# A change to a kernel

A Trainium2 kernel in Tile. Each change is traced through the code before it is run; then its result is given, and at the end why.

## The inputs

From the reference program:

~~~python
D_MODEL = 1024
BATCH = 1
SEQ = 256
DEPTH = 1
HG_HEADS = 4
HG_KDIM = 128
HG_VDIM = 128
HG_KWIDTH = HG_HEADS * HG_KDIM
HG_WIDTH = HG_HEADS * HG_VDIM
DA_HEADS = 4
DA_HEAD_DIM = 64
DA_WIDTH = DA_HEADS * 2 * DA_HEAD_DIM
MIX_WIDTH = HG_WIDTH + DA_WIDTH
IN_SIZES = (HG_KWIDTH, HG_KWIDTH, HG_WIDTH, HG_WIDTH, DA_WIDTH, DA_WIDTH, DA_WIDTH)
IN_WIDTH = sum(IN_SIZES)
D_FF = -(-8 * D_MODEL // (3 * 256)) * 256
CHUNK = 64
Q_BLOCK = 128
EPS = 1e-6
N_MOD = 6
GLA_HEADS = 4
GLA_DK = 128
GLA_DV = 256
GLA_QK = GLA_HEADS * GLA_DK
GLA_V = GLA_HEADS * GLA_DV
GLA_GATE_RANK = 16
GLA_GATE_TEMP = 16.0
RET_HEADS = 4
RET_DK = 256
RET_DV = 512
RET_QK = RET_HEADS * RET_DK
RET_V = RET_HEADS * RET_DV
ROPE_BASE = 10000.0
IN_SPLITS = (GLA_QK, GLA_QK, GLA_V, GLA_V, GLA_GATE_RANK, RET_QK, RET_QK, RET_V, RET_V, D_MODEL, D_MODEL)
D_IN = sum(IN_SPLITS)
N_GROUPS = 4
EXPERTS_PER_GROUP = 8
N_EXPERTS = N_GROUPS * EXPERTS_PER_GROUP
TOP_K_IN_GROUP = 2
EXPERT_HIDDEN = 512
def setup_inputs(seed=0):
    out = dict(first_inputs(seed))
    for name, value in second_inputs(seed + 1).items():
        if name != "x":
            out[name + "_2"] = value
    return out
def setup_inputs(seed=0):
    import zlib
    import numpy as np
    out = dict(_drawn_inputs(seed))
    spreads = {}
    factors = {'hgrn_gnorm_w': 3.169,
     'diff_lambda_k1': 5.668,
     'diff_lambda_q2': 5.68,
     'diff_subln_w': 7.13,
     'norm2_w': 5.772,
     'gla_norm_w_2': 11.398,
     'ret_norm_w_2': 11.847,
     'router_group_b_2': 9.086,
     'norm_ffn_w_2': 3.438,
     'router_expert_b_2': 8.0}
    for name, (base, spread) in spreads.items():
        noise = np.random.default_rng([zlib.crc32(name.encode()), seed]).standard_normal(out[name].shape)
        drawn = base * np.exp(spread * noise) if base else spread * noise
        out[name] = __import__('jax').numpy.asarray(drawn.astype(out[name].dtype))
    for name, factor in factors.items():
        out[name] = (out[name] * factor).astype(out[name].dtype)
    return out
~~~

## The kernel

This version passes the check below. Parts that the changes do not touch are left out, as marked.

~~~python
from contextlib import ExitStack
import concourse.bass as bass
import concourse.tile as tile
from concourse import mybir
from concourse._compat import with_exitstack
F32 = mybir.dt.float32
F32R = mybir.dt.float32r
I32 = mybir.dt.int32
AF = mybir.ActivationFunctionType
ALU = mybir.AluOpType
AX = mybir.AxisListType
PSUM = bass.MemoryType.PSUM
# ... lines 13 to 26 left out
C_THETA = C_REV + 36
C_RES = C_THETA + 4
# ... lines 29 to 57 left out
class XT:
    def __init__(self):
        self.h, self.l = [], []
    def add(self, h, l):
        self.h.append(h)
        self.l.append(l)
class Net:
    def __init__(self, ctx, tc, t, out, cap=64, dbg=None):
# ... lines 66 to 68 left out
        self.const = ent(tc.tile_pool(name="const", bufs=1))
        self.small = ent(tc.tile_pool(name="small", bufs=1))
        self.ps = ent(tc.tile_pool(name="ps", bufs=8, space=PSUM))
        self.st = ent(tc.tile_pool(name="st", bufs=NST))
    def dump(self, name, ap):
        if name in self.dbg:
            self.nc.gpsimd.dma_start(self.dbg[name], ap)
    def psum(self):
        return self.ps.tile([128, 512], F32, name="acc")[:, :]
    def w4(self, dt=F32, n=1024):
        return self.p4.tile([128, n], dt, name="w4", tag="w4")[:, :]
# ... lines 80 to 86 left out
        t = self.st.tile([128, 2048], F32, name="stage", tag="stage")
# ... lines 88 to 90 left out
    def split_w(self, src, shape):
# ... lines 92 to 99 left out
        hv, lv = h[:, :n].rearrange(pat, **kw), l[:, :n].rearrange(pat, **kw)
# ... lines 101 to 115 left out
        for _ in range(n):
# ... lines 117 to 121 left out
    def drain(self, g=None):
        while self.bg if g is None else g in self.bg:
            self.pump()
    def unit_b(self, st, x, c0, nk, outs, first, last, rot=False):
# ... lines 126 to 130 left out
        for f, o in enumerate(outs):
            for c in range(nk):
                ws = slice(c * 256 + f * 128, c * 256 + (f + 1) * 128)
                nc.tensor.matmul(o, h[:, ws], x.h[c0 + c], start=first and c == 0, stop=False)
                nc.tensor.matmul(o, h[:, ws], x.l[c0 + c], start=False, stop=False)
                nc.tensor.matmul(o, l[:, ws], x.h[c0 + c], start=False, stop=last and c == nk - 1)
    def load_b(self, w, col):
        return self.load(w[:, col:col + 256].rearrange("(c p) n -> p c n", p=128), 8, 256)
    def proj_b(self, w, col, ncol, x, cb, rot=False, rate=1):
        for u in range(ncol // 256):
            st = self.load_b(w, col + 256 * u)
            p = self.psum()
            self.unit_b(st, x, 0, 8, (p[:, :256], p[:, 256:]), True, True, rot)
            cb(u, p)
            self.pump(rate)
    def proj_a(self, w, col, x, cb, rate=1):
        nc = self.nc
        p = [self.psum(), self.psum()]
        for u in range(2):
            st = self.load(w[u * 512:(u + 1) * 512, col:col + 512].rearrange("(c p) n -> p c n", p=128), 4, 512)
            h, l = self.split_w(st, (4, 512))
            for j in range(4):
                c = u * 4 + j
                hs, ls = h[:, j * 512:(j + 1) * 512], l[:, j * 512:(j + 1) * 512]
                for t in range(2):
                    xh, xl = x.h[c][:, t * 128:(t + 1) * 128], x.l[c][:, t * 128:(t + 1) * 128]
                    nc.tensor.matmul(p[t], xh, hs, start=c == 0, stop=False)
                    nc.tensor.matmul(p[t], xh, ls, start=False, stop=False)
                    nc.tensor.matmul(p[t], xl, hs, start=False, stop=c == 7)
            if not u:
                self.pump(rate)
        for t in range(2):
            cb(t, p[t])
        self.pump(rate)
# ... lines 165 to 180 stand in the diff
            st = self.load(w[g * 128:(g + 2) * 128, :].rearrange("(c p) n -> p c n", p=128), 2, 1024)
            h, l = self.split_w(st, (2, 1024))
# ... lines 183 to 194 stand in the diff
        v, r = self.sm(w), self.sm(w)
        nc.vector.tensor_scalar(v, ss, 1.0 / n, EPS, op0=ALU.mult, op1=ALU.add)
        nc.gpsimd.tensor_tensor(r, v, self.neghalf[:, :w], op=ALU.pow)
        return r
# ... lines 199 to 204 left out
    def mean_eps(self, ss, mul=None):
# ... lines 206 to 210 left out
        nc.vector.tensor_scalar(v, v, 1.0 / D, EPS, op0=ALU.mult, op1=ALU.add)
# ... lines 212 to 218 left out
    def norm_rows(self, h):
        xn = []
        for t in range(2):
            j = self.w4()
            r = self.row_rstd(h[t], j)
# ... lines 224 to 238 stand in the diff
                pi = p[:, i * 256:(i + 1) * 256]
                if shift is None:
                    nc.scalar.activation(x.h[k], pi, AF.Copy, scale=scale(k))
                    nc.vector.scalar_tensor_tensor(x.l[k], pi, scale(k), x.h[k].bitcast(F32), op0=ALU.mult, op1=ALU.subtract)
                else:
                    ui = u[:, i * 256:(i + 1) * 256]
                    nc.scalar.activation(x.h[k], pi, AF.Identity, scale=scale(k), bias=shift(k))
                    nc.vector.tensor_scalar(ui, pi, scale(k), shift(k), op0=ALU.mult, op1=ALU.add)
                    nc.vector.tensor_sub(x.l[k], ui, x.h[k].bitcast(F32))
        return x
    def bcast_row(self, ap, n, dt=F32):
        return bass.AP(tensor=ap.tensor, offset=ap.offset, ap=[[0, 128], [1, n]])
    def setup(self):
        nc, t = self.nc, self.t
        cst = self.const.tile([128, C_RES], F32, name="cst")
        self.cst = cst
        rows = [("c", 0, 8), ("b_ada", 0, 16), ("b_ada", 3072, 16), ("norm1_w", 0, 8), ("norm2_w", 0, 8),
                ("hgrn_lb_logits", 0, 8), ("hgrn_gnorm_w", 0, 1), ("diff_subln_w", 0, 1), ("norm_mix_w_2", 0, 8),
                ("gla_gk_bias_2", 0, 4), ("gla_norm_w_2", 0, 2), ("ret_norm_w_2", 0, 16)]
        n = sum(r for _, _, r in rows)
        rt = self.w2()[:n, :128]
# ... lines 260 to 269 stand in the diff
        self.neghalf = self.const.tile([128, 16], F32, name="neghalf")
        nc.vector.memset(self.neghalf, -0.5)
        self.scanm = self.const.tile([128, 1024], F32, name="scanm")
        nc.gpsimd.memset(self.scanm, 1.0)
        nc.gpsimd.memset(self.scanm.rearrange("p (b i) -> p b i", i=64)[:, :, 0:1], 0.0)
        p = self.psum()
# ... lines 276 to 287 stand in the diff
        nc = self.nc
        s = self.sm(8)
        nc.scalar.activation(s, self.c("c", 0, 8), AF.Silu)
        self.spad = self.const.tile([128, 8, 32], F32, name="spad")
        nc.vector.memset(self.spad, 0.0)
        nc.vector.tensor_copy(self.spad[:, :, 0:1], s[:, :, None])
        self.modc = self.const.tile([128, 4, 8], F32, name="modc")
        self.modn = {}
    def gate_tile(self, part):
        g = self.w4()
        a = self.t["b_ada"]
        self.nc.sync.dma_start(g, bass.AP(tensor=a.tensor, offset=a.offset + part * 1024, ap=[[0, 128], [1, 1024]]))
        self.modn[part] = g
    def ada(self, part):
        nc, t = self.nc, self.t
# ... lines 303 to 308 stand in the diff
            p = self.psum()
            for k in range(2):
                st = self.load(t["w_ada"][0, k * 512:(k + 1) * 512, c0:c0 + 512].rearrange("(c p) n -> p c n", p=128), 4, 512)
                for j in range(4):
                    nc.tensor.matmul(p[32 * j:32 * (j + 1), :], self.spad[:, 4 * k + j, :], st[:, j, :],
# ... lines 314 to 329 stand in the diff
        at = [self.w2() for _ in range(2)]
        out += at
        for a in at:
            nc.gpsimd.memset(a, 0.0)
        gk, gq = self.w4(), self.w4()
        b64 = f(b, 64)
        nc.vector.tensor_sub(f(gk, 64), b64, b64[:, :, 63:64].to_broadcast([128, 16, 64]))
        nc.scalar.activation(gk, gk, AF.Exp, scale=-es)
        nc.scalar.activation(gq, b, AF.Exp, scale=es)
        eb = self.sm(16)
        nc.scalar.activation(eb, b64[:, :, 63], AF.Exp, scale=es)
        nc.vector.tensor_mul(gk, gk, k)
        yield
# ... lines 343 to 345 left out
        for h in range(4):
            nc.vector.tensor_scalar(sx[:, h * 64:(h + 1) * 64], g3(gk, h, 0), eb[:, h * 4 + 1:h * 4 + 2], None, op0=ALU.mult)
            nc.vector.tensor_scalar(sx[:, 256 + h * 64:256 + (h + 1) * 64], g3(gq, h, 3), eb[:, h * 4 + 2:h * 4 + 3], None, op0=ALU.mult)
        yield
        for i in range(2):
            p = self.psum()
# ... lines 352 to 355 left out
        p = self.psum()
        for h in range(4):
            for c, qs in enumerate((g3(gq, h, 2), sx[:, 256 + h * 64:256 + (h + 1) * 64])):
                for half, ks in enumerate((sx[:, h * 64:(h + 1) * 64], g3(gk, h, 1))):
                    nc.tensor.matmul(p[half * 64:(half + 1) * 64, h * 128 + c * 64:h * 128 + (c + 1) * 64], ks, qs,
                                     start=True, stop=True, tile_position=(0, 64 * half))
        atx = self.w2()
        nc.scalar.activation(atx, p, AF.Copy)
        out.append(atx)
        yield
        def factors(m):
            if not m:
                return None
            d = self.w4()
            bm = f(b, 2 * m)
            nc.vector.tensor_sub(f(d, 2 * m), bm, bm[:, :, m - 1:m].to_broadcast([128, 512 // m, 2 * m]))
            lo, hi = f(d, 2 * m)[:, :, :m], f(d, 2 * m)[:, :, m:]
            nc.scalar.activation(lo, lo, AF.Exp, scale=-es)
            nc.scalar.activation(hi, hi, AF.Exp, scale=es)
            nc.vector.tensor_mul(lo, lo, f(k, 2 * m)[:, :, :m])
            nc.vector.tensor_mul(hi, hi, f(q, 2 * m)[:, :, m:])
            return d
        d = factors(LEVELS[0])
        yield
        for n, m in enumerate(LEVELS):
            nxt = factors(LEVELS[n + 1]) if n + 1 < len(LEVELS) else None
            w = 64 if m else 128
            mask = self.cst[:, C_MASK + n * 64:C_MASK + n * 64 + w].bitcast(I32)
            p = None
            for i in range(2):
                if p is None or not m:
                    p = self.psum()
                for h in range(4):
                    o = i * 256 + h * 64 if m else h * 128
                    for half in range(2):
                        s0 = h * 256 + i * 128 + half * 64
# ... lines 392 to 397 left out
                        nc.tensor.matmul(p[half * 64:(half + 1) * 64, o:o + w], left, right, start=True, stop=True,
                                         tile_position=(0, 64 * half))
# ... lines 400 to 408 left out
            yield
    def cumsum(self, la):
        b = self.w4()
        self.nc.vector.tensor_tensor_scan(b, self.scanm, la, 0.0, op0=ALU.mult, op1=ALU.add)
        return b
    def apply_scores(self, at, atx, i, h, o, v):
        nc = self.nc
        s = slice(h * 128, (h + 1) * 128)
# ... lines 417 to 423 stand in the diff
        ss = self.sm(nh)
        for b, p in enumerate(ps):
            sq = self.w2()
# ... lines 427 to 432 stand in the diff
                nc.vector.tensor_mul(y.rearrange("p (h v) -> p h v", h=per), p.rearrange("p (h v) -> p h v", h=per),
                                     r[:, b * per:(b + 1) * per, None].to_broadcast([128, per, dv]))
            else:
                for h in range(per):
# ... lines 437 to 443 stand in the diff
        p = self.psum()
        for j in range(4):
            nc.tensor.transpose(p[:, j * 128:(j + 1) * 128], y[:, j * 128:(j + 1) * 128], self.ident)
        v = lambda a: a.rearrange("p (c t) -> p c t", c=4)
        hi, lo = [v(a)[:, :, i * 128:(i + 1) * 128] for a in (dst.h4[c0 // 4], dst.l4[c0 // 4])]
        if n <= 2:
            for j in range(n):
                e = slice(j, 4, n)
                nc.scalar.activation(hi[:, e, :], v(p)[:, e, :], AF.Copy, scale=w[:, j:j + 1])
                nc.vector.scalar_tensor_tensor(lo[:, e, :], v(p)[:, e, :], w[:, j:j + 1], hi[:, e, :].bitcast(F32),
                                               op0=ALU.mult, op1=ALU.subtract)
        else:
            u = v(self.w2())
            nc.vector.tensor_mul(u, v(p), w[:, :, None].to_broadcast([128, 4, 128]))
            self.split_x(hi, lo, u)
    def new_xt4(self, nch):
        x = XT()
        x.h4, x.l4 = [], []
        for i in range(0, nch, 4):
            h, l = self.w4(F32R), self.w4(F32R)
            x.h4.append(h)
            x.l4.append(l)
            for j in range(4):
                x.add(h[:, j * 256:(j + 1) * 256], l[:, j * 256:(j + 1) * 256])
        return x
    def first(self):
# ... lines 470 to 473 left out
        lb = self.const.tile([128, 4], F32, name="lb")
        olb = self.const.tile([128, 4], F32, name="olb")
# ... lines 476 to 478 left out
        nc.scalar.activation(e0, e0, AF.Exp)
        nc.scalar.activation(e1, e1, AF.Exp)
        nc.vector.tensor_add(e1, e1, e0)
# ... lines 482 to 502 stand in the diff
            s = slice(i * 512, (i + 1) * 512)
            nc.scalar.activation(f[:, s], p, AF.Sigmoid)
            for j in range(2):
                hd = 2 * i + j
                s = slice(hd * 256, (hd + 1) * 256)
                nc.vector.tensor_scalar(f[:, s], f[:, s], olb[:, hd:hd + 1], lb[:, hd:hd + 1], op0=ALU.mult, op1=ALU.add)
            s = slice(i * 512, (i + 1) * 512)
            nc.vector.tensor_scalar(k[:, s], f[:, s], -1.0, 1.0, op0=ALU.mult, op1=ALU.add)
# ... lines 511 to 513 left out
        def keep(dst, scale=1.0):
            def cb(i, p):
                if scale == 1.0:
                    nc.vector.tensor_copy(dst[:, i * 512:(i + 1) * 512], p)
                else:
                    nc.vector.tensor_scalar(dst[:, i * 512:(i + 1) * 512], p, scale, None, op0=ALU.mult)
            return cb
        self.proj_b(w, 0, 512, u, keep(q))
        res = []
        v, g, mix = self.w4(), self.w4(), []
        def hgrn():
            yield from self.decay_scores(q, k, b, 1.0, res)
# ... lines 526 to 545 stand in the diff
        def attention():
            def weights(i, hd):
                n = 128 * (i + 1)
                slope = 2.0 ** (-2.0 * (hd + 1))
                s = self.w2()
                s3 = s.rearrange("p (m k) -> p m k", m=2)[:, :, :n]
                for m in range(2):
                    p = self.psum()
# ... lines 554 to 556 left out
                    nc.vector.scalar_tensor_tensor(s3[:, m, :], dist_t[:, 256 * i:256 * i + n], slope, p[:, :n],
                                                   op0=ALU.mult, op1=ALU.add)
                mx, sm = self.sm(2), self.sm(2)
                nc.vector.tensor_reduce(mx, s3, axis=AX.X, op=ALU.max, negate=True)
                for m in range(2):
                    nc.scalar.activation(s3[:, m, :], s3[:, m, :], AF.Exp, bias=mx[:, m:m + 1], accum_out=sm[:, m:m + 1])
                r = self.sm(2)
                nc.vector.reciprocal(r, sm)
                nc.vector.tensor_mul(r[:, 1:2], r[:, 1:2], nlam)
                nc.scalar.activation(s3[:, 1, :], s3[:, 1, :], AF.Copy, scale=r[:, 1:2])
                nc.vector.scalar_tensor_tensor(s3[:, 0, :], s3[:, 0, :], r[:, 0:1], s3[:, 1, :], op0=ALU.mult, op1=ALU.add)
# ... lines 568 to 570 left out
            yield
            for j, (i, hd) in enumerate(todo):
                nxt = weights(*todo[j + 1]) if j < 7 else None
                n = 128 * (i + 1)
                pt = self.psum()
                for kt in range(i + 1):
                    nc.tensor.transpose(pt[:, kt * 128:(kt + 1) * 128], s[:, kt * 128:(kt + 1) * 128], self.ident)
                nc.scalar.activation(wts[i][:, hd * n:hd * n + n], pt[:, :n], AF.Copy)
                s = nxt
                yield
# ... lines 581 to 602 stand in the diff
                y = self.w2()
# ... lines 604 to 616 stand in the diff
            sg = []
            def on_g(i, p):
                s = self.w2()
                nc.scalar.activation(s, p, AF.Silu)
                sg.append(s)
            def on_u(i, p):
                s = sg[i]
                nc.vector.tensor_mul(s, s, p)
                x = self.w4(F32R)
                self.split_x(x[:, :512], x[:, 512:], s)
                for j in range(2):
                    ff.add(x[:, j * 256:(j + 1) * 256], x[:, 512 + j * 256:512 + (j + 1) * 256])
            self.proj_b(t["w_ffn_gate"][0], g0, n, u, on_g)
            self.proj_b(t["w_ffn_up"][0], g0, n, u, on_u)
        fw = self.w4()
# ... lines 632 to 635 left out
        self.rows_a(t["w_ffn_down"][0], DFF // 128, ff, add_gated(5))
        self.dump("h2", h[0])
        self.xn = []
        for i in range(2):
            y, j = self.w4(), self.w4()
            s1 = self.square_sum(h[i], j)
            nc.vector.tensor_mul(y, h[i], fw)
            s2 = self.square_sum(y, j)
            v1 = self.mean_eps(s1)
            r1 = self.inv_sqrt(v1)
# ... lines 646 to 655 stand in the diff
        pi_ = self.w2(I32)[:, :256]
        nc.sync.dma_start(pi_, self.bcast_row(t["positions_2"], 256))
        ang = self.w2()
        a = ang[:, :256]
        nc.vector.tensor_copy(a, pi_)
        nc.vector.tensor_scalar(a, a, self.cst[:, C_THETA:C_THETA + 1], None, op0=ALU.mult)
# ... lines 662 to 664 left out
        for sh in (5, 13, 21):
            q = math.floor(rest * 2 ** sh) / 2 ** sh
            parts.append(q)
            rest -= q
        parts.append(rest)
        magic = 12582912.0
        for i, off in enumerate((0.25, 0.0)):
            kk = self.w2()
            k, x = kk[:, :256], self.trig[:, i, :]
            nc.vector.tensor_scalar(k, a, 1.0 / two_pi, off, op0=ALU.mult, op1=ALU.add)
            nc.vector.tensor_scalar(k, k, magic, None, op0=ALU.add)
            nc.vector.tensor_scalar(k, k, magic, None, op0=ALU.subtract)
            nc.vector.tensor_copy(x, a)
            for q in parts:
                nc.vector.scalar_tensor_tensor(x, k, -q, x, op0=ALU.mult, op1=ALU.add)
            if off:
                nc.vector.tensor_scalar(x, x, math.pi / 2, None, op0=ALU.add)
            nc.vector.tensor_scalar(x, x, 3.1415925, -3.1415925, op0=ALU.min, op1=ALU.max)
            nc.scalar.activation(x, x, AF.Sin)
# ... lines 684 to 690 stand in the diff
        st = self.load(w[:, 3072:3200].rearrange("(c p) n -> p c n", p=128), 8, 128)
        p = self.psum()
        wh, wl = self.split_w(st, (8, 128))
# ... lines 694 to 700 left out
        self.proj_b(w, 0, 512, u, lambda i, p: nc.scalar.activation(q[:, i * 512:(i + 1) * 512], p, AF.Copy, scale=128.0 ** -0.5))
        la = self.w4()
        for i in range(2):
            p = self.psum()
            z, e = self.w2(), self.w2()
            for j in range(2):
                hd = 2 * i + j
                nc.tensor.matmul(p[:, j * 256:(j + 1) * 256], gup[0:16, hd * 128:(hd + 1) * 128], gd[0:16, :256], start=True, stop=True)
                nc.vector.tensor_scalar(z[:, j * 256:(j + 1) * 256], p[:, j * 256:(j + 1) * 256],
                                        self.c("gla_gk_bias_2", hd), None, op0=ALU.add)
            nc.scalar.activation(e, z, AF.Abs)
            nc.scalar.activation(e, e, AF.Exp, scale=-1.0)
            nc.scalar.activation(e, e, AF.Ln, bias=1.0)
            nc.vector.scalar_tensor_tensor(la[:, i * 512:(i + 1) * 512], z, 0.0, e, op0=ALU.min, op1=ALU.subtract)
        b = self.cumsum(la)
        self.proj_b(w, 512, 512, u, lambda i, p: nc.scalar.activation(k[:, i * 512:(i + 1) * 512], p, AF.Copy))
        v = [self.w4(), self.w4()]
        gg = [self.w4(), self.w4()]
        res, ot = [], []
        def gla():
            yield from self.decay_scores(q, k, b, 1.0 / 16.0, res)
# ... lines 722 to 735 stand in the diff
                        lambda i, p, g=g: nc.scalar.activation(v[i][:, g * 512:(g + 1) * 512], p, AF.Copy))
        for g in range(2):
            self.proj_a(w, 2048 + 512 * g, u,
                        lambda i, p, g=g: nc.scalar.activation(gg[i][:, g * 512:(g + 1) * 512], p, AF.Silu))
# ... lines 740 to 742 left out
        for base in (3088, 4112):
            tiles = [self.w4(), self.w4()]
# ... lines 745 to 753 left out
            qk.append(tiles)
        ot.append(self.new_xt4(8))
        ma = [self.w4(), self.w4()]
# ... lines 757 to 761 left out
        dec_t = self.w4()
        nc.sync.dma_start(dec_t, t["cst"][:, C_DECAY:C_DECAY + 1024])
        self.drain()
        self.proj_b(t["w_branch_gla_2"][0], 0, 1024, ot[0], mul_ma)
        rv, rg, rt = [], [], self.new_xt4(16)
        def scores(hd):
            qs, ks = [x[hd // 2][:, (hd % 2) * 512:(hd % 2 + 1) * 512] for x in qk]
            dec = dec_t[:, 256 * hd:256 * (hd + 1)]
            a = self.w2()
            p = self.psum()
            for e in range(2):
                nc.tensor.matmul(p[:, :256], ks[:, e * 256:e * 256 + 128], qs[:, e * 256:(e + 1) * 256], start=e == 0, stop=e == 1)
            for e in range(2):
                nc.tensor.matmul(p[:, 256:384], ks[:, e * 256 + 128:(e + 1) * 256], qs[:, e * 256 + 128:(e + 1) * 256], start=e == 0, stop=e == 1)
# ... lines 776 to 778 left out
        def retention():
            a = scores(0)
            yield
            for hd in range(4):
                while len(rg) <= hd:
                    yield
                ys = []
                for i in range(2):
# ... lines 787 to 797 left out
                    nc.vector.tensor_scalar(y, o, mv[:, 0:1], r, op0=ALU.subtract, op1=ALU.mult)
                    nc.gpsimd.tensor_mul(y, y, rg[hd][:, i * 512:(i + 1) * 512])
                    ys.append(y)
                a = scores(hd + 1) if hd < 3 else None
                yield
                for i in range(2):
                    self.to_xt(ys[i], self.c("ret_norm_w_2", 4 * hd, 4), rt, 4 * hd, i)
                yield
        self.bg.append(retention())
        for hd in range(4):
            x = self.w4()
            self.proj_a(w, 5136 + 512 * hd, u, lambda i, p, x=x: nc.scalar.activation(x[:, i * 512:(i + 1) * 512], p, AF.Copy))
            rv.append(x)
            x = self.w4()
            self.proj_a(w, 7184 + 512 * hd, u, lambda i, p, x=x: nc.scalar.activation(x[:, i * 512:(i + 1) * 512], p, AF.Silu))
            rg.append(x)
        mb = [self.w4(), self.w4()]
        self.proj_b(w, 10256, 1024, u,
                    lambda i, p: nc.scalar.activation(mb[i // 2][:, (i % 2) * 512:(i % 2 + 1) * 512], p, AF.Sigmoid))
        self.drain()
        mt = self.new_xt4(8)
        wr = t["w_branch_ret_2"][0]
        for g in range(4):
            ps = [self.psum(), self.psum()]
            for j in range(2):
                self.unit_b(self.load_b(wr[1024 * j:1024 * (j + 1), :], 256 * g), rt, 8 * j, 8, [x[:, :256] for x in ps], j == 0, j == 1)
            for f in range(2):
                c = 2 * g + f
                s = slice((c % 4) * 256, (c % 4 + 1) * 256)
                nc.vector.tensor_mul(mb[c // 4][:, s], mb[c // 4][:, s], ps[f][:, :256])
# ... lines 828 to 832 left out
        self.rows_a(t["w_out_2"][0], 8, mt, add_h)
        self.dump("h3", h[0])
    def route(self):
        nc, t = self.nc, self.t
        h = self.h
# ... lines 838 to 844 stand in the diff
        br = mo.tile([128, 36], F32, name="br")
        nc.scalar.dma_start(br[:, 0:4], self.bcast_row(t["router_group_b_2"], 4))
        nc.scalar.dma_start(br[:, 4:36], self.bcast_row(t["router_expert_b_2"], 32))
        self.uh = [mo.tile([128, 1024], F32R, name=f"uh{i}") for i in range(2)]
        self.ul = [mo.tile([128, 1024], F32R, name=f"ul{i}") for i in range(2)]
        u = []
        for i in range(2):
            x = self.tmp.tile([128, 1024], F32, name="u3", tag="t4", bufs=3)
            r = self.row_rstd(h[i], x)
            nc.vector.scalar_tensor_tensor(x.rearrange("t (c p) -> t p c", c=8), h[i].rearrange("t (p c) -> t p c", c=8), r,
                                           fw.rearrange("t (p c) -> t p c", c=8), op0=ALU.mult, op1=ALU.mult)
            self.split_x(self.uh[i], self.ul[i], x)
            u.append(x)
        ut = self.tmp.tile([128, 2048], F32, name="ut", tag="xg")
        for c in range(0, 8, 2):
            p = self.psum()
            for j in range(2):
                for i in range(2):
                    nc.tensor.transpose(p[:, j * 256 + i * 128:j * 256 + (i + 1) * 128], u[i][:, (c + j) * 128:(c + j + 1) * 128], self.ident)
            (nc.vector.tensor_copy if c % 4 else nc.scalar.copy)(ut[:, c * 256:(c + 2) * 256], p)
        lg = mo.tile([128, 2, 36], F32, name="lg")
# ... lines 866 to 872 stand in the diff
        def tl(n):
            nb[0] += 1
            return mo.tile([128, 2, n], F32, name=f"r{nb[0]}")
        def first_max(x, n, rev):
            m, e, f = tl(1), tl(n), tl(1)
            V.tensor_reduce(m, x, axis=AX.X, op=ALU.max)
            V.tensor_tensor(e, x, m.to_broadcast([128, 2, n]), op=ALU.is_equal)
            V.tensor_mul(e, e, rev[:, None, :].to_broadcast([128, 2, n]))
            V.tensor_reduce(f, e, axis=AX.X, op=ALU.max)
            V.tensor_tensor(e, e, f.to_broadcast([128, 2, n]), op=ALU.is_equal)
            return m, e
        rev4, rev32 = self.cst[:, C_REV:C_REV + 4], self.cst[:, C_REV + 4:C_REV + 36]
# ... lines 885 to 887 left out
        V.tensor_tensor(ge, gl, gm.to_broadcast([128, 2, 4]), op=ALU.subtract)
        nc.scalar.activation(ge, ge, AF.Exp)
        V.tensor_reduce(gs, ge, axis=AX.X, op=ALU.add)
        V.reciprocal(gs, gs)
        pen, em = tl(4), tl(32)
        V.tensor_scalar(pen, goh, 1e30, -1e30, op0=ALU.mult, op1=ALU.add)
# ... lines 894 to 902 left out
        V.scalar_tensor_tensor(em2, o1, -1e30, em, op0=ALU.mult, op1=ALU.add)
# ... lines 904 to 906 left out
        nc.scalar.activation(e, e, AF.Exp)
        V.tensor_scalar(w1, e, 1.0, None, op0=ALU.add)
# ... lines 909 to 912 left out
        g2 = tl(32)
# ... lines 914 to 934 left out
        self.late = tl(32)
        V.tensor_scalar(self.late, self.rank, float(self.cap), None, op0=ALU.is_ge)
# ... lines 937 to 943 left out
        for half in range(2):
# ... lines 945 to 952 left out
    def experts(self):
        nc, t = self.nc, self.t
        h = self.h
        mo, tmp = self.mo, self.tmp
# ... lines 957 to 959 left out
        NR = 4
        for rd in range(NE // NR):
# ... lines 962 to 970 left out
            xg = tmp.tile([128, 8, NR * 64], F32, name="xg", tag="xg")
# ... lines 972 to 979 left out
            for pr in range(NR // 2):
# ... lines 981 to 994 left out
                h4 = hid.rearrange("s (p c) -> s c p", c=4)
# ... lines 996 to 1022 left out
    def overflow(self):
# ... lines 1024 to 1026 left out
        with tc.If(n > self.cap):
            with tc.tile_pool(name="ov", bufs=1) as ov:
                ut = self.tmp.tile([128, 8, 256], F32, name="ovu", tag="xg")
# ... lines 1030 to 1037 left out
                with tc.For_i(0, NE, 1) as e:
                    w = {}
                    for name, k in (("expert_w_gate_2", 8), ("expert_w_up_2", 8), ("expert_w_down_2", 4)):
                        w[name] = []
                        for half in range(2):
                            x = self.st.tile([128, 2048], F32, name="ovw", tag="stage")
                            nc.sync.dma_start(x.rearrange("p (c n) -> p c n", c=k // 2),
                                              t[name][0, bass.ds(e, 1)].rearrange("o (p c) n -> p (o c) n", c=k)[:, half * k // 2:(half + 1) * k // 2, :])
                            w[name].append(x)
                    wd = w["expert_w_down_2"]
                    gate = ov.tile([128, 2], F32, name="ovgt")
                    nc.vector.tensor_copy(gate, self.late[:, :, bass.ds(e, 1)].rearrange("p i o -> p (i o)"))
                    hid = self.tmp.tile([128, 4, 256], F32, name="ovh", tag="t4", bufs=3)
                    for f in range(4):
                        pg, pu = self.psum(), self.psum()
                        for p, name in ((pg, "expert_w_gate_2"), (pu, "expert_w_up_2")):
                            for c in range(8):
                                w4 = w[name][c // 4].rearrange("p (c m f) -> p c f m", c=4, f=4)
                                nc.tensor.matmul(p[:, :256], w4[:, c % 4, f, :], ut[:, c, :], start=c == 0, stop=c == 7)
                        nc.scalar.activation(hid[:, f, :], pg[:, :256], AF.Silu)
                        nc.vector.tensor_mul(hid[:, f, :], hid[:, f, :], pu[:, :256])
                    for i in range(2):
                        for q in range(2):
                            p = self.psum()
# ... lines 1062 to 1065 left out
                            nc.vector.scalar_tensor_tensor(h[i][:, s], p, gate[:, i:i + 1], h[i][:, s], op0=ALU.mult, op1=ALU.add)
    def finish(self):
        nc = self.nc
        fw = self.tmp.tile([128, 1024], F32, name="fwl", tag="t4", bufs=3)
        nc.scalar.dma_start(fw, self.bcast_row(self.t["norm_final_w_2"], D))
        for i in range(2):
            o = self.tmp.tile([128, 1024], F32, name="fo", tag="t4", bufs=3)
            r = self.row_rstd(self.h[i], o)
            nc.vector.scalar_tensor_tensor(o, self.h[i], r, fw, op0=ALU.mult, op1=ALU.mult)
            (nc.sync, nc.scalar)[i].dma_start(self.out[0, i * 128:(i + 1) * 128, :], o)
    def run(self):
        tc, nc, t = self.tc, self.nc, self.t
        self.h = [self.const.tile([128, 1024], F32, name=f"h{i}") for i in range(2)]
        with tc.tile_pool(name="ph", bufs=2, reuse_waits="tile") as ph, \
                tc.tile_pool(name="p4", bufs=20, reuse_waits="tile") as p4, \
                tc.tile_pool(name="p2", bufs=9, reuse_waits="tile") as p2:
            self.ph, self.p4, self.p2 = ph, p4, p2
# ... lines 1083 to 1094 stand in the diff
                tc.tile_pool(name="mo", bufs=1, reuse_waits="tile") as mo, \
                tc.tile_pool(name="tmp", bufs=2, reuse_waits="tile") as tmp:
            self.st2, self.mo, self.tmp = st2, mo, tmp
            self.route()
            self.experts()
            self.overflow()
            self.finish()
_INS = ["x", "c", "w_ada", "b_ada", "norm1_w", "w_in", "hgrn_lb_logits", "hgrn_gnorm_w", "diff_lambda_q1",
        "diff_lambda_k1", "diff_lambda_q2", "diff_lambda_k2", "diff_subln_w", "w_out", "norm2_w", "w_ffn_gate",
        "w_ffn_up", "w_ffn_down", "final_norm_w", "positions_2", "norm_mix_w_2", "w_in_2", "gla_gk_up_2",
        "gla_gk_bias_2", "gla_norm_w_2", "w_branch_gla_2", "ret_norm_w_2", "w_branch_ret_2", "w_out_2",
# ... lines 1106 to 1108 left out
def kernel_body(ctx: ExitStack, tc: tile.TileContext, t: dict, out: bass.AP, **kw):
    Net(ctx, tc, t, out, **kw).run()
def kernel(**inputs):
# ... lines 1112 to 1118 left out
    for name in _INS + ["cst"]:
        a = _constants() if name == "cst" else _np.ascontiguousarray(inputs[name])
# ... lines 1121 to 1127 left out
~~~

## The check

Each version is built for the chip and then run in the instruction-level simulator with its race detector on. The run must end, and the outputs must be finite and agree with the reference within bounds. A version can fail by a data race, a semaphore race, a deadlock, NaN or inf, wrong values, a read of memory that it has not written, or a refusal by the build. The simulator fills memory that was never written with NaN and refuses most reads of bytes that still belong to an earlier tile. Tile gives a tile its slot at its first write; tiles of one tag take their slots in the order in which the code first writes them, while other ready work may be reordered; a deadlock over slots is found when the kernel is built. The race detector takes semaphore waits and drains, with what follows from them, as order. Queue order serves between TensorE's matmuls and transposes, except in the row-tile case below; on another engine it does not order a compute instruction's write after an earlier compute instruction's read, whatever the distance. It also counts as data races, when nothing orders them, two engines on one PSUM bank and 32-partition quadrant, reads included; two matmuls from different row tiles of one tiling mode into one bank and quadrant; and two Pool instructions in which different Q7 cores both read or both write the same 16 partitions, the cores being counted from each operand's start partition. A wait on an engine's compute instruction covers its earlier compute instructions. Most reads of SBUF or PSUM bytes last written under another tensor's name are refused, padding included.

## Change 1, to the kernel above

~~~diff
--- before.py
+++ after.py
@@ -165,16 +165,16 @@
     def rows_a(self, w, nk, x, cb, rate=0):
         nc = self.nc
         p = [[self.psum() for _ in range(2)] for _ in range(2)]
-        def block(c0, h, l, ts):
+        def block(c0, h, l, ts, qs):
             for j in range(2):
                 c = c0 + j
                 for t in ts:
                     xh, xl = x.h[c][:, t * 128:(t + 1) * 128], x.l[c][:, t * 128:(t + 1) * 128]
                     s = [slice(j * 1024 + q * 512, j * 1024 + (q + 1) * 512) for q in range(2)]
-                    for q in range(2):
+                    for q in qs:
                         nc.tensor.matmul(p[t][q], xh, h[:, s[q]], start=c == 0, stop=False)
                         nc.tensor.matmul(p[t][q], xh, l[:, s[q]], start=False, stop=False)
-                    for q in range(2):
+                    for q in qs:
                         nc.tensor.matmul(p[t][q], xl, h[:, s[q]], start=False, stop=c == nk - 1)
         held = []
         for g in range(0, nk, 2):
@@ -183,12 +183,12 @@
             if g + 4 >= nk:
                 held.append((g, h, l))
             else:
-                block(g, h, l, (0, 1))
+                block(g, h, l, (0, 1), (0, 1))
                 self.pump(rate)
         for t in range(2):
-            for c0, h, l in held:
-                block(c0, h, l, (t,))
             for q in range(2):
+                for c0, h, l in held:
+                    block(c0, h, l, (t,), (q,))
                 cb(t, q, p[t][q])
     def rstd(self, ss, n, w):
         nc = self.nc
@@ -224,15 +224,20 @@
             self.nc.vector.tensor_scalar(j, h[t], r, None, op0=ALU.mult)
             xn.append(j)
         return xn
-    def norm_cols(self, xn, scale, shift=None):
+    def norm_tr(self, xn):
+        nc = self.nc
+        ps = [self.psum() for _ in range(4)]
+        for t in range(2):
+            for c in range(8):
+                i = c % 2
+                nc.tensor.transpose(ps[c // 2][:, i * 256 + t * 128:i * 256 + (t + 1) * 128],
+                                    xn[t][:, c * 128:(c + 1) * 128], self.ident)
+        return ps
+    def norm_cols(self, ps, scale, shift=None):
         nc = self.nc
         x = self.new_xt(8)
         for c in range(0, 8, 2):
-            p = self.psum()
-            for t in range(2):
-                for i in range(2):
-                    nc.tensor.transpose(p[:, i * 256 + t * 128:i * 256 + (t + 1) * 128],
-                                        xn[t][:, (c + i) * 128:(c + i + 1) * 128], self.ident)
+            p = ps[c // 2]
             u = self.w2() if shift is not None else None
             for i in range(2):
                 k = c + i
@@ -260,10 +265,16 @@
         r0, self.col = 0, {}
         for name, o, r in rows:
             a = t[name]
-            nc.sync.dma_start(rt[r0:r0 + r, :], bass.AP(tensor=a.tensor, offset=a.offset + o, ap=[[128, r], [1, 128]]))
+            nc.scalar.dma_start(rt[r0:r0 + r, :], bass.AP(tensor=a.tensor, offset=a.offset + o, ap=[[128, r], [1, 128]]))
             self.col.setdefault(name, r0)
             r0 += r
-        nc.sync.dma_start(cst[:, :128], t["cst"][:, :128])
+        nc.scalar.dma_start(cst[:, :128], t["cst"][:, :128])
+        for i in range(2):
+            nc.scalar.dma_start(self.h[i], t["x"][0, i * 128:(i + 1) * 128, :])
+        self.lv = self.const.tile([1, 4, 64], F32, name="lv")
+        for i, m in enumerate(("diff_lambda_q1", "diff_lambda_q2", "diff_lambda_k1", "diff_lambda_k2")):
+            nc.scalar.dma_start(self.lv[:, i, :], t[m])
+        nc.scalar.dma_start(cst[:, 128:], t["cst"][:, 128:C_RES])
         self.ident = cst[:, C_ID:C_ID + 128]
         self.ones = self.const.tile([128, 128], F32, name="ones")
         nc.vector.memset(self.ones, 1.0)
@@ -276,12 +287,6 @@
         nc.tensor.transpose(p[:, :n], rt, self.ident[:n, :n])
         self.cols = self.const.tile([128, n], F32, name="cols")
         nc.vector.tensor_copy(self.cols, p[:, :n])
-    def early_loads(self):
-        nc, t = self.nc, self.t
-        nc.sync.dma_start(self.cst[:, 128:], t["cst"][:, 128:C_RES])
-        self.lv = self.const.tile([1, 4, 64], F32, name="lv")
-        for i, n in enumerate(("diff_lambda_q1", "diff_lambda_q2", "diff_lambda_k1", "diff_lambda_k2")):
-            nc.sync.dma_start(self.lv[:, i, :], t[n])
     def c(self, name, i=0, n=1):
         return self.cols[:, self.col[name] + i:self.col[name] + i + n]
     def ada_setup(self):
@@ -303,6 +308,7 @@
         col = {0: 0, 1: 1, 3: 2, 4: 3}
         if part in (2, 5):
             self.gate_tile(part)
+        late = None
         for half in range(2):
             c0 = part * 1024 + half * 512
             hs = slice(half * 512, (half + 1) * 512)
@@ -314,16 +320,22 @@
                                      start=k == 0, stop=k == 1, tile_position=(0, 32 * j))
             m = self.w2()
             nc.scalar.activation(m, p, AF.Copy)
-            q = self.psum()
-            if part in (2, 5):
-                g = self.modn[part]
-                nc.tensor.matmul(q, self.ones, m, start=True, stop=True)
-                nc.vector.tensor_add(g[:, hs], g[:, hs], q)
-            else:
-                for i in range(4):
-                    nc.tensor.matmul(q[:, i:i + 1], m[:, i * 128:(i + 1) * 128], self.ones[:, 0:1], start=True, stop=True)
-                nc.vector.tensor_add(self.modc[:, col[part], half * 4:(half + 1) * 4], q[:, :4],
-                                     self.c("b_ada", col[part] * 8 + half * 4, 4))
+            yield
+            def finish(m=m, hs=hs, half=half):
+                q = self.psum()
+                if part in (2, 5):
+                    g = self.modn[part]
+                    nc.tensor.matmul(q, self.ones, m, start=True, stop=True)
+                    nc.vector.tensor_add(g[:, hs], g[:, hs], q)
+                else:
+                    for i in range(4):
+                        nc.tensor.matmul(q[:, i:i + 1], m[:, i * 128:(i + 1) * 128], self.ones[:, 0:1], start=True, stop=True)
+                    nc.vector.tensor_add(self.modc[:, col[part], half * 4:(half + 1) * 4], q[:, :4],
+                                         self.c("b_ada", col[part] * 8 + half * 4, 4))
+            if late:
+                late()
+            late = finish
+        late()
     def decay_scores(self, q, k, b, es, out):
         nc = self.nc
         f = lambda a, n: a.rearrange("p (b i) -> p b i", i=n)
@@ -417,7 +429,7 @@
         if i:
             nc.tensor.matmul(o, atx[:, s], v(0), start=True, stop=False)
         nc.tensor.matmul(o, at[i][:, s], v(i), start=not i, stop=True)
-    def gated_t(self, ps, nh, gate, weight, dst, i):
+    def gated(self, ps, nh, gate):
         nc = self.nc
         per = nh // len(ps)
         dv = 512 // per
@@ -427,6 +439,7 @@
             nc.scalar.activation(sq, p, AF.Square)
             nc.vector.tensor_reduce(ss[:, b * per:(b + 1) * per], sq.rearrange("p (h v) -> p h v", h=per), axis=AX.X, op=ALU.add)
         r = self.rstd(ss, dv, nh)
+        ys = []
         for b, p in enumerate(ps):
             y = self.w2()
             if gate is None:
@@ -437,7 +450,8 @@
                     s = slice(h * dv, (h + 1) * dv)
                     nc.vector.scalar_tensor_tensor(y[:, s], p[:, s], r[:, b * per + h:b * per + h + 1], gate(b)[:, s],
                                                    op0=ALU.mult, op1=ALU.mult)
-            self.to_xt(y, weight, dst, 4 * b, i)
+            ys.append(y)
+        return ys
     def to_xt(self, y, w, dst, c0, i):
         nc = self.nc
         n = w.shape[1]
@@ -482,21 +496,10 @@
         nc.vector.reciprocal(e1, e1)
         nc.vector.tensor_mul(lb, e0, e1)
         nc.vector.tensor_scalar(olb, lb, -1.0, 1.0, op0=ALU.mult, op1=ALU.add)
-        lv = self.lv
-        lm = self.const.tile([1, 8], F32, name="lm")
-        nc.vector.tensor_mul(lv[:, 0:2, :], lv[:, 0:2, :], lv[:, 2:4, :])
-        nc.vector.tensor_reduce(lm[:, 0:2], lv[:, 0:2, :], axis=AX.X, op=ALU.add)
-        nc.scalar.activation(lm[:, 2:4], lm[:, 0:2], AF.Exp)
-        nc.vector.tensor_sub(lm[:, 4:5], lm[:, 3:4], lm[:, 2:3])
-        nc.vector.tensor_scalar(lm[:, 5:6], lm[:, 4:5], 0.2, None, op0=ALU.subtract)
-        nlam = self.const.tile([128, 1], F32, name="nlam")
-        p = self.psum()
-        nc.tensor.matmul(p[:, 0:1], self.ones[0:1, :], lm[:, 5:6], start=True, stop=True)
-        nc.vector.tensor_copy(nlam, p[:, 0:1])
         h = self.h
         a1 = self.const.tile([128, 8], F32, name="a1")
         nc.vector.scalar_tensor_tensor(a1, self.modc[:, 1, :], 1.0, self.c("norm1_w", 0, 8), op0=ALU.add, op1=ALU.mult)
-        u = self.norm_cols(self.xn, lambda k: a1[:, k:k + 1], lambda k: self.modc[:, 0, k:k + 1])
+        u = self.norm_cols(self.tr, lambda k: a1[:, k:k + 1], lambda k: self.modc[:, 0, k:k + 1])
         w = t["w_in"][0]
         q, k, f = self.w4(), self.w4(), self.w4()
         def on_f(i, p):
@@ -526,20 +529,36 @@
             while not mix:
                 yield
             mx_ = mix[0]
+            os = []
             for i in range(2):
                 o = self.psum()
                 for hd in range(4):
                     self.apply_scores(res[:2], res[2], i, hd, o[:, hd * 128:(hd + 1) * 128],
                                       lambda tt, hd=hd: v[:, tt * 512 + hd * 128:tt * 512 + (hd + 1) * 128])
-                self.gated_t([o], 4, lambda b_, i=i: g[:, i * 512:(i + 1) * 512], self.c("hgrn_gnorm_w"), mx_, i)
-                yield
+                os.append(o)
+            ys = [self.gated([os[i]], 4, lambda b_, i=i: g[:, i * 512:(i + 1) * 512])[0] for i in range(2)]
+            yield
+            for i in range(2):
+                self.to_xt(ys[i], self.c("hgrn_gnorm_w"), mx_, 0, i)
+            yield
         self.bg.append(hgrn())
         aq, ak, av = self.w4(), self.w4(), self.w4()
         dist_t = self.w2()
         nc.sync.dma_start(dist_t, t["cst"][:, C_DIST:C_DIST + 512])
         self.proj_b(w, 2048, 512, u, keep(aq, 0.125))
-        self.ada(2)
+        self.bg.append(self.ada(2))
         self.proj_b(w, 2560, 512, u, keep(ak))
+        lv = self.lv
+        lm = self.const.tile([1, 8], F32, name="lm")
+        nc.vector.tensor_mul(lv[:, 0:2, :], lv[:, 0:2, :], lv[:, 2:4, :])
+        nc.vector.tensor_reduce(lm[:, 0:2], lv[:, 0:2, :], axis=AX.X, op=ALU.add)
+        nc.scalar.activation(lm[:, 2:4], lm[:, 0:2], AF.Exp)
+        nc.vector.tensor_sub(lm[:, 4:5], lm[:, 3:4], lm[:, 2:3])
+        nc.vector.tensor_scalar(lm[:, 5:6], lm[:, 4:5], 0.2, None, op0=ALU.subtract)
+        nlam = self.const.tile([128, 1], F32, name="nlam")
+        p = self.psum()
+        nc.tensor.matmul(p[:, 0:1], self.ones[0:1, :], lm[:, 5:6], start=True, stop=True)
+        nc.vector.tensor_copy(nlam, p[:, 0:1])
         sub = self.const.tile([128, 1], F32, name="sub")
         nc.vector.tensor_scalar(sub, self.c("diff_subln_w"), 0.8, None, op0=ALU.mult)
         wts = [self.w2(), self.w4()]
@@ -581,22 +600,27 @@
         att = attention()
         self.bg.append(att)
         self.proj_a(w, 1024, u, lambda i, p: nc.scalar.activation(v[:, i * 512:(i + 1) * 512], p, AF.Copy), rate=2)
-        self.ada(3)
+        self.bg.append(self.ada(3))
         self.proj_a(w, 1536, u, lambda i, p: nc.scalar.activation(g[:, i * 512:(i + 1) * 512], p, AF.Silu), rate=2)
-        self.ada(4)
+        self.bg.append(self.ada(4))
         mix.append(self.new_xt4(8))
         mixt = mix[0]
         self.proj_a(w, 3072, u, lambda i, p: nc.scalar.activation(av[:, i * 512:(i + 1) * 512], p, AF.Copy), rate=3)
         self.drain()
-        class Off:
-            h4, l4 = mixt.h4[1:], mixt.l4[1:]
+        os = []
         for i in range(2):
             o = self.psum()
             for hd in range(4):
                 for kt in range(i + 1):
                     nc.tensor.matmul(o[:, hd * 128:(hd + 1) * 128], wts[i][:, (hd * (i + 1) + kt) * 128:(hd * (i + 1) + kt + 1) * 128],
                                      av[:, kt * 512 + hd * 128:kt * 512 + (hd + 1) * 128], start=kt == 0, stop=kt == i)
-            self.gated_t([o], 4, None, sub, Off, i)
+            os.append(o)
+        ays = [self.gated([o], 4, None)[0] for o in os]
+        def att_t():
+            for i in range(2):
+                self.to_xt(ays[i], sub, mixt, 4, i)
+            yield
+        self.bg.append(att_t())
         def add_gated(part):
             def cb(i, q_, p):
                 s = slice(q_ * 512, (q_ + 1) * 512)
@@ -604,13 +628,16 @@
                 nc.vector.tensor_mul(y, p, self.modn[part][:, s])
                 nc.vector.tensor_add(h[i][:, s], h[i][:, s], y)
             return cb
-        self.rows_a(t["w_out"][0], 8, mixt, add_gated(2))
+        self.rows_a(t["w_out"][0], 8, mixt, add_gated(2), rate=1)
+        self.drain()
         self.dump("h1", h[0])
         a2 = self.const.tile([128, 8], F32, name="a2")
         nc.vector.scalar_tensor_tensor(a2, self.modc[:, 3, :], 1.0, self.c("norm2_w", 0, 8), op0=ALU.add, op1=ALU.mult)
-        xn = self.norm_rows(h)
-        self.ada(5)
-        u = self.norm_cols(xn, lambda k_: a2[:, k_:k_ + 1], lambda k_: self.modc[:, 2, k_:k_ + 1])
+        g2 = self.ada(5)
+        next(g2)
+        tr = self.norm_tr(self.norm_rows(h))
+        u = self.norm_cols(tr, lambda k_: a2[:, k_:k_ + 1], lambda k_: self.modc[:, 2, k_:k_ + 1])
+        self.bg.append(g2)
         ff = XT()
         for g0 in range(0, DFF, 256):
             n = 256
@@ -646,10 +673,10 @@
             rr = self.sm(1)
             nc.vector.reciprocal(rr, v1)
             r2 = self.inv_sqrt(self.mean_eps(s2, rr))
-            nc.vector.tensor_scalar(h[i], y, r1, None, op0=ALU.mult)
-            nc.vector.tensor_scalar(y, y, r1, r2, op0=ALU.mult, op1=ALU.mult)
-            self.xn.append(y)
-        self.dump("x1", h[0])
+            x = self.w4()
+            nc.vector.tensor_scalar(x, y, r1, r2, op0=ALU.mult, op1=ALU.mult)
+            self.xn.append(x)
+            self.x1 = getattr(self, "x1", []) + [(h[i], y, r1)]
     def rope(self):
         import math
         nc, t = self.nc, self.t
@@ -684,7 +711,10 @@
     def second(self):
         nc, t = self.nc, self.t
         h = self.h
-        u = self.norm_cols(self.xn, lambda k_: self.c("norm_mix_w_2", k_))
+        u = self.norm_cols(self.norm_tr(self.xn), lambda k_: self.c("norm_mix_w_2", k_))
+        for hi, y, r1 in self.x1:
+            nc.vector.tensor_scalar(hi, y, r1, None, op0=ALU.mult)
+        self.dump("x1", h[0])
         w = t["w_in_2"][0]
         q, k = self.w4(), self.w4()
         gup = self.gup
@@ -722,14 +752,17 @@
             while not ot:
                 yield
             ot_ = ot[0]
+            oo = []
             for i in range(2):
                 os = [self.psum(), self.psum()]
                 for hd in range(4):
                     self.apply_scores(res[:2], res[2], i, hd, os[hd // 2][:, (hd % 2) * 256:(hd % 2 + 1) * 256],
                                       lambda tt, hd=hd: v[tt][:, hd * 256:(hd + 1) * 256])
+                ys = self.gated(os, 4, lambda b_, i=i: gg[i][:, b_ * 512:(b_ + 1) * 512])
                 yield
-                self.gated_t(os, 4, lambda b_, i=i: gg[i][:, b_ * 512:(b_ + 1) * 512], self.c("gla_norm_w_2", 0, 2), ot_, i)
-                yield
+                for b_ in range(2):
+                    self.to_xt(ys[b_], self.c("gla_norm_w_2", 0, 2), ot_, 4 * b_, i)
+            yield
         self.bg.append(gla())
         for g in range(2):
             self.proj_a(w, 1024 + 512 * g, u,
@@ -838,7 +871,8 @@
         const, mo = self.const, self.mo
         fw = self.tmp.tile([128, 1024], F32, name="fwn", tag="t4", bufs=3)
         nc.scalar.dma_start(fw, self.bcast_row(t["norm_ffn_w_2"], D))
-        wr = mo.tile([128, 8, 36], F32, name="wr")
+        wr = self.tmp.tile([128, 8, 128], F32, name="wr", tag="xg")
+        nc.gpsimd.memset(wr, 0.0)
         nc.scalar.dma_start(wr[:, :, 0:4], t["router_group_w_2"][0].rearrange("(p c) n -> p c n", c=8))
         for g in range(4):
             nc.scalar.dma_start(wr[:, :, 4 + 8 * g:12 + 8 * g], t["router_expert_w_2"][0, g].rearrange("(p c) n -> p c n", c=8))
@@ -866,7 +900,7 @@
         for i in range(2):
             p = self.psum()
             for c in range(8):
-                nc.tensor.matmul(p[:, :36], ut[:, c * 256 + i * 128:c * 256 + (i + 1) * 128], wr[:, c, :], start=c == 0, stop=c == 7)
+                nc.tensor.matmul(p[:, :128], ut[:, c * 256 + i * 128:c * 256 + (i + 1) * 128], wr[:, c, :], start=c == 0, stop=c == 7)
             nc.vector.tensor_add(lg[:, i, :], p[:, :36], br)
         V = nc.vector
         nb = [0]
@@ -1083,12 +1117,13 @@
             self.bg = []
             self.setup()
             self.ada_setup()
-            self.ada(1)
-            for i in range(2):
-                nc.sync.dma_start(self.h[i], t["x"][0, i * 128:(i + 1) * 128, :])
-            self.xn = self.norm_rows(self.h)
-            self.ada(0)
-            self.early_loads()
+            s1 = self.ada(1)
+            next(s1)
+            self.tr = self.norm_tr(self.norm_rows(self.h))
+            for _ in s1:
+                pass
+            for _ in self.ada(0):
+                pass
             self.first()
             self.second()
         with tc.tile_pool(name="st2", bufs=NST2, reuse_waits="tile") as st2, \
~~~

### Trace

**Step 1, the hunks in order.**
- `rows_a`: `block` gains `qs`; the held groups run per (t, q), on four PSUM tiles.
- `norm_tr`/`norm_cols`: 16 transposes go into four PSUM tiles, held until `norm_cols` reads them.
- `setup`: loads move to the ACT queue; `x`, `lv` and the rest of `cst` join them; `early_loads` goes.
- `ada`: becomes a generator; `m` (tag w2) lives across a yield; `finish` runs later.
- `gated_t` becomes `gated`, which returns `ys`; `to_xt` is called apart.
- `first`: `lm`/`nlam` move; `hgrn` holds two PSUM tiles; ada(2), (3), (4), (5) go to the background; `att_t` is new; `rows_a` gets rate=1.
- Residual: `x` is a new w4 tile; `h[i]` is written in `second`, from `self.x1`.
- `gla`: same split of `gated` and `to_xt`.
- `route`: `wr` becomes [128, 8, 128] under tag xg, zeroed by Pool; matmul N is 128.
- `run`: `s1` is stepped by hand.

**Step 2, `rows_a`.** Does each accumulator still start once and stop once? With nk=8: g=0 and g=2 run `block(g, h, l, (0, 1), (0, 1))`, so c=0 gives `start=c == 0` to all four tiles. g=4 and 6 are held. Then (0,0) takes c=4..7, its last matmul having `stop=c == nk - 1`, then `cb(0, 0, ...)`; (0,1), (1,0), (1,1) follow. With nk=22, g=18 and 20 are held. Each tile is a whole bank, so the evacuation of p[0][0] beside matmuls into p[0][1] touches another bank. Sums and order per tile are the same set of products.

**Step 3, `att_t` against `rows_a`.** Are chunks 4..7 of `mixt` written before they are read? After `self.drain()` the list is empty, and `att_t` is its only member. Block g=0 reads c=0,1, which `hgrn` wrote in the drain. Then `self.pump(rate)` with rate 1 steps `att_t`, which does both `to_xt(ays[i], sub, mixt, 4, i)` before its yield, into `dst.h4[1]`. Block g=2 reads c=2,3; the second pump ends the generator. Only after that do the held groups read c=4..7. PSUM: four accumulators plus one per `to_xt`, at most six of eight. The old `Off` used c0=0 on `h4[1:]`; c0=4 indexes the same tile. It closes at `if g + 4 >= nk`.

**Step 4, `norm_tr`.** For c=5, t=1: ps[2], i=1, columns 384..511. `norm_cols` at c=4 takes ps[2] and for i=1 reads columns 256..511, chunk 5. The indices agree. In `run` four banks stay held while `s1` and ada(0) need `p` and `q` in turn; four slots remain. In `first` nothing printed takes PSUM before `norm_cols`, since the `nlam` matmul moved later. Each of these transposes writes its own columns and nothing accumulates there, so cleared written-bits do no harm, as the Trainium skill's page "PSUM — Partial Sum Buffer" describes.

**Step 5, setup.** Who writes what `norm_tr` reads first? `self.h` is created at the top of `run`, before `setup`, and filled there; `self.ident` comes from `cst[:, :128]`. `self.lv` is created and filled there too. The remaining `cst` columns are loaded before any reader. Waits on these loads are Tile's.

**Step 6, `ada` by hand.** First next: half 0, four column tiles, `tile_position=(0, 32 * j)`, all in row tile 0; `m0` is written; yield. Second: `late` is finish0; half 1 writes `m1`; yield. Third: `late()` for half 0, then finish1 by the last `late()`. The defaults `m=m, hs=hs, half=half` bind each half. ada(1) and ada(0) end in `run` before `a1` and `modc[:, 0, ...]` are read. ada(2), (3), (4) end at the drain, before `add_gated(2)` and `a2`. ada(5) is stepped once, then needs two more pumps; the FFN's 11 rounds with two `proj_b` each give 22, all before `add_gated(5)`. No pump is called inside a generator.

**Step 7, w2 slots.** Can the nine w2 slots deadlock? The body of `pump` is left out. Taking turns, the state while attention runs is at most two `at`, `atx`, `dist_t`, `wts[0]`, `s` and `nxt`, which is seven, plus ada(3)'s `m0` and `m1` and ada(4)'s `m0`: ten. That is above nine. Is the tenth's wait circular? If `nxt` waits, `s` is freed by its transposes into `pt`, and these do not read `nxt`. The `m` tiles are freed by `finish` matmuls, which do not read it either. These may be scheduled ahead. PSUM: `nxt`'s two score tiles may sit full, leaving six for `pt`, `q`, the two accumulators of `proj_a` and the rest. One circle would need `wts[0]` to be first written behind `nxt` while all nine are held; that first write comes when attention's first item is copied, and at that point the turn-taking count is about seven. If pump works on the head only, the generators end one after another and the count is smaller. No cycle is found, but the exact order is not visible.

**Step 8, moved `lm`/`nlam`.** The block stands after `proj_b(w, 2560, ...)`. Its reader `weights` runs only from `att`, appended later. `p` there is a fresh PSUM tile, read at once. It closes.

**Step 9, `hgrn` and `gla`.** `hgrn` fills two `o` tiles, and both `gated` calls read them before the yield, so no PSUM tile crosses it. `ys[i]` then goes to c0=0 for t=i. `gla` holds two per i, evacuated before its yield; `to_xt(ys[b_], ..., 4 * b_, i)` matches the old `4 * b`. `self.drain()` precedes the use of `ot[0]`.

**Step 10, the residual.** Is `h[i]` read between its old and new write? The printed lines read `h[i]` in `square_sum` and in `y = h*fw`, and next in `second` after the new `tensor_scalar(hi, y, r1, ...)`. `y` is no longer overwritten, since `x` takes the scaled result. `r1` lives longer; `sm` is left out, so its slot rule cannot be seen. Four or five w4 tiles here are far from 20.

**Step 11, `route`.** Tag xg has two slots: `wr` (1024 floats) and `ut` (2048) are live together and fill both. The next printed xg tile is in `experts`, after the logits matmuls release them. `nc.gpsimd.memset(wr, 0.0)` writes SBUF, legal for Pool, and covers columns 36..127 before the loads; the loads overlap it, so Tile orders them after it. `p[:, :128]` fits one bank, and only `p[:, :36]` is added to `br`.

**Step 12, weighing.** No certain fault appears. The riskiest new accesses are the late writes of `mixt` chunks 4..7, closed by `self.pump(rate)` after block g=0, and the w2 pressure from background `m` tiles, which stalls without a visible cycle. What remains doubtful is a slot deadlock through the unseen `pump` or `sm`. The forecast is that the version will pass.

Verdict before the run: it passes the check (chance of passing: 80 in 100).

### Result

The version passed the check.

## Why change 1 passed

A near version deadlocked:

~~~text
DeadlockException: Deadlock detected!
Tile stage_7261 (needed by I-7262, InstDMACopy from kernel.py::983) is waiting for a slot of tag 'stage' (without tag= or offset=, a tile's tag is its name) of pool 'st' (bufs=6); all of that tag's slots are held by stage_7159, stage_7161, stage_7163, stage_7165, stage_7183, stage_7185.
Tile u3_6974 (needed by I-6976, InstActivation from kernel.py::203) is waiting for a slot of tag 't4' of pool 'tmp' (bufs=3); all of that tag's slots are held by fwn_6946, u3_6962, wr_6948.
[cut]
~~~

From that version to this one:

~~~diff
--- before.py
+++ after.py
@@ -872,5 +872,5 @@
         fw = self.tmp.tile([128, 1024], F32, name="fwn", tag="t4", bufs=3)
         nc.scalar.dma_start(fw, self.bcast_row(t["norm_ffn_w_2"], D))
-        wr = self.tmp.tile([128, 8, 128], F32, name="wr", tag="t4", bufs=3)
+        wr = self.tmp.tile([128, 8, 128], F32, name="wr", tag="xg")
         nc.gpsimd.memset(wr, 0.0)
         nc.scalar.dma_start(wr[:, :, 0:4], t["router_group_w_2"][0].rearrange("(p c) n -> p c n", c=8))
~~~

The easiest place to break was the slot count in `route`. Tag t4 has `bufs=3`, and three of its tiles must be live together there. `fwn` is read while each `u3` is made. Both `u3` tiles stay in `u` until the transposes, since each `p` takes `u[i]` for i=0 and 1.

`wr` must also last until the logits matmuls. Those read `ut`, which is filled from both `u3` tiles. Putting `wr` under t4 makes four live tiles for three slots.

The near version's message shows that: `u3_6974`, the second `u3`, waits while `fwn_6946`, `u3_6962` and `wr_6948` hold t4. `fwn` is still needed to make the second `u3`. `wr` waits for matmuls that need it. The first `u3` is likely held by transposes grouped with the second's. The waiting `stage_7261` is likely a follow-on, since the two versions differ only in the tag of `wr`.

In this version `tag="xg"` keeps `wr` out of t4. Pool `tmp` has `bufs=2`, so `wr` and `ut` take the two xg slots and t4 keeps exactly three. The next printed xg tile, `xg` in `experts`, waits only for logits and transposes that do not need it. The slot rule comes from the code's `bufs` values and the message.

On a chip. No chip run of this version is shown, and a pass in the simulator leaves that open.

The trace in hindsight. The forecast was right. Step 11 decided the sensitive place: it counted `wr` and `ut` as filling both xg slots, and let the `experts` tile wait for their release. It did not count t4, where `fwn` and two `u3` tiles fill all three slots, nor see why `wr` could not stand there. Step 12 instead named the `mixt` writes and w2 pressure as the risks.

Steps 7 and 10 rested on left-out lines, the body of `pump` and of `sm`. The build ended without a deadlock, so the doubts of step 12 about both are settled for this version; the ten-tile w2 count of step 7 is not itself confirmed.

To carry over. When a tile moves from its own slot to a shared tag, count the tiles of that tag that must be live together, from the first write to the last use of each, against its `bufs`. Also check that whatever frees a slot does not depend on the tile waiting for it.
